# A change to a kernel

A Trainium2 kernel in raw Bass. Each change is traced through the code before it is run; then its result is given, and at the end why.

## The inputs

From the reference program:

~~~python
D_MODEL = 1024
BATCH = 1
SEQ = 256
DEPTH = 1
EPS = 1e-6
CHUNK = 64
GLA_HEADS = 4
GLA_DK = 128
GLA_DV = 256
GLA_QK = GLA_HEADS * GLA_DK
GLA_V = GLA_HEADS * GLA_DV
GLA_GATE_RANK = 16
GLA_GATE_TEMP = 16.0
RET_HEADS = 4
RET_DK = 256
RET_DV = 512
RET_QK = RET_HEADS * RET_DK
RET_V = RET_HEADS * RET_DV
ROPE_BASE = 10000.0
IN_SPLITS = (GLA_QK, GLA_QK, GLA_V, GLA_V, GLA_GATE_RANK, RET_QK, RET_QK, RET_V, RET_V, D_MODEL, D_MODEL)
D_IN = sum(IN_SPLITS)
N_GROUPS = 4
EXPERTS_PER_GROUP = 8
N_EXPERTS = N_GROUPS * EXPERTS_PER_GROUP
TOP_K_IN_GROUP = 2
EXPERT_HIDDEN = 512
EXPERT_BLOCK = 128
DEPTH_2 = 2
N_MIXERS = 2
N_HGRN_LAYERS = (DEPTH_2 + 1) // 2
N_MLA_LAYERS = DEPTH_2 // 2
RMS_EPS = 1e-6
HGRN_EXPAND = 128
HGRN_HEADS = D_MODEL // HGRN_EXPAND
HGRN_VDIM = D_MODEL // HGRN_HEADS
HGRN_CHUNK = 64
MLA_HEADS = D_MODEL // 128
MLA_NOPE = 128
MLA_ROPE = 64
MLA_QK_HEAD = MLA_NOPE + MLA_ROPE
MLA_V_HEAD = 128
MLA_Q_LORA = D_MODEL // 4
ROPE_THETA = 10000.0
def setup_inputs(seed=0):
    out = dict(first_inputs(seed))
    for name, value in second_inputs(seed + 1).items():
        if name != "x":
            out[name + "_2"] = value
    return out
def setup_inputs(seed=0):
    import zlib
    import numpy as np
    out = dict(_drawn_inputs(seed))
    spreads = {}
    factors = {'gla_norm_w': 2.866,
     'router_group_b': 2.753,
     'router_expert_b': 3.168,
     'norm_mix_2': 3.07,
     'norm_ffn_2': 2.961,
     'hgrn_out_norm_2': 4.305,
     'mla_q_a_norm_2': 8.0,
     'mla_kv_a_norm_2': 8.0,
     'mla_q_norm_2': 8.0,
     'mla_k_norm_2': 8.0,
     'ffn_conv_b_2': 5.889}
    for name, (base, spread) in spreads.items():
        noise = np.random.default_rng([zlib.crc32(name.encode()), seed]).standard_normal(out[name].shape)
        drawn = base * np.exp(spread * noise) if base else spread * noise
        out[name] = __import__('jax').numpy.asarray(drawn.astype(out[name].dtype))
    for name, factor in factors.items():
        out[name] = (out[name] * factor).astype(out[name].dtype)
    return out
~~~

## The kernel

This version passes the check below. Parts that the changes do not touch are left out, as marked.

~~~python
from contextlib import ExitStack
import numpy as np
import concourse.bass as bass
from concourse import mybir
F32 = mybir.dt.float32
F32R = mybir.dt.float32r
I32 = mybir.dt.int32
U32 = mybir.dt.uint32
U8 = mybir.dt.uint8
ALU = mybir.AluOpType
ACT = mybir.ActivationFunctionType
AX = mybir.AxisListType
P = 128
T = 256
D = 1024
# ... lines 16 to 22 left out
NE = 32
CAP = 32
# ... lines 25 to 32 left out
NPRM = _at
CCOL = {}
# ... lines 35 to 38 left out
    CCOL[_name], CWIDTH[_name] = _at, _n
    _at += _n
NCST = _at
# ... lines 42 to 45 left out
    def inc(self, *key, by=1):
        self.n += by
        self.value[key] = self.n
        return self.sem, by
    def mark(self, *key):
        self.value[key] = self.n
    def got(self, *key):
        return self.sem, self.value.get(key)
# ... lines 54 to 56 left out
    def wait_ge(self, sem, value):
        if self.passed.get(sem.name, 0) < value:
            self.passed[sem.name] = value
            self.engine.wait_ge(sem, value)
# ... lines 61 to 95 left out
    def wait_ge(self, sem, value):
        pass
    def then_inc(self, sem, value):
        return self
# ... lines 100 to 104 left out
        self.ap, self.taken = ap, []
# ... lines 106 to 109 left out
    for _ in range(n):
        yield
def program(nc, io, out):
    with ExitStack() as ctx:
        signals = []
        def new(name):
            signals.append(Signal(ctx.enter_context(nc.semaphore(name))))
            return signals[-1]
        banks_ps = [ctx.enter_context(nc.psum_tensor(f"bank{i}", [P, 512], F32)) for i in range(8)]
        build = layout(nc, io, out, new, banks_ps)
        quiet = Rehearsal()
        before, fallback, after = build(quiet, quiet, quiet, quiet, quiet)
# ... lines 122 to 127 left out
        before, fallback, after = build(*engines)
# ... lines 129 to 131 left out
        with nc.If(most > CAP):
            fallback()
        nc.end_ifs()
        for e, k in zip(engines, kept):
# ... lines 136 to 142 stand in the diff
        return nc.alloc_sbuf_tensor_at(f"{name}_{made[0]}", list(shape), dt, offset=offset)
    class Room:
        def __init__(self, place, limit):
            self.place, self.limit = place, limit
        def skip(self, nbytes):
            o = self.place
            self.place += (nbytes + 31) // 32 * 32
            assert self.place <= self.limit, (self.place, self.limit)
            return o
        def new(self, shape, dt=F32, name="t"):
            return at(self.skip(int(np.prod(shape[1:])) * (1 if dt is U8 else 4)), shape, dt, name)
    fixed = Room(base, top)
    H = fixed.new([P, 2, D], F32, "H")
    xh_at = fixed.place
# ... lines 157 to 162 left out
    prm, cst = fixed.new([P, NPRM], F32, "prm"), fixed.new([P, NCST], F32, "cst")
# ... lines 164 to 166 left out
    region = fixed.place
# ... lines 168 to 171 left out
    def C(name, p=P):
        return cst[0:p, CCOL[name]:CCOL[name] + CWIDTH[name]]
    def PR(name, i, n=1):
        return prm[:, PCOL[name] + i:PCOL[name] + i + n]
    ident = C("ident")
    tiles, units = [], []
    def cols(K, src, c0, n=256):
# ... lines 179 to 209 left out
    for o, n, cut in ((o_rv, 8, halves_k), (o_rg, 8, halves_c), (o_ma, 4, halves_c), (o_mb, 4, halves_c)):
# ... lines 211 to 219 left out
    N1, TILES1 = len(units), len(tiles)
# ... lines 221 to 243 left out
    for c0, n in ((256, 256), (512, 64), (0, 256)):
# ... lines 245 to 262 left out
    gla_at = m.place
    gq, gk, gv = m.new([P, 4 * T]), m.new([P, 4 * T]), m.new([P, 2, D])
    sig_at = m.place
# ... lines 266 to 275 left out
    RH, RL = at(rv_at, [P, 16, T], F32R, "RH"), at(gla_at, [P, 16, T], F32R, "RL")
# ... lines 277 to 279 left out
    tmp2 = at(m.place, [P, 4, T], F32, "tmp2")
# ... lines 281 to 283 left out
    rows, rows2, vm = m.new([8, T]), m.new([8, T]), m.new([P, 2, 16])
    gup, gd = at(rg_at, [16, 512], F32, "gup"), at(rg_at + 2048, [16, T], F32, "gd")
# ... lines 286 to 315 stand in the diff
    fx = at(us_at + 8 * 8192, [P, 8, T], F32, "fx")
    fh, ft = at(us_at + 9 * 8192, [P, 4, T], F32, "fh"), at(us_at + 9 * 8192 + 4096, [P, T], F32, "ft")
    f_slots = [n for n, o in enumerate(where) if us_at + 16384 <= o < us_at + 10 * 8192]
    w_items = []
    for e in range(NE + 1):
        w_items += [(e, 0, 0), (e, 1, 0), (e, 0, 1), (e, 1, 1)] if e < NE else []
        w_items += [(e - 1, 2, 0), (e - 1, 2, 1)] if e else []
# ... lines 323 to 329 stand in the diff
    slot_end = {s: max(n for n in range(NW) if w_slot[n] == s) for s in range(NS)}
    BRANCH = 13
    N_BRANCH = w_old.index(at_item[BRANCH, 1, 1]) + 1
    again = [max(n for n in range(N_BRANCH) if w_slot[n] == i) for i in f_slots]
    def w_view(n):
        s = wslot[w_slot[n]]
# ... lines 336 to 338 left out
    def w_source(n):
        e, j, half = w_items[n]
        if j < 2:
            return (wg, wu)[j][e, 512 * half:512 * half + 512, :].rearrange("(p four) c -> p (four c)", p=P, four=4)
        return wd[e, 256 * half:256 * half + 256, :].rearrange("(p two) c -> p (two c)", p=P, two=2)
    def w_used(n):
        e, j, half = w_items[n]
        return ("gu", e, half) if j < 2 else ("dn", e, half)
    m = Room(region, end2)
    OH2, OL2 = m.new([P, 8, T], F32R, "OH2"), m.new([P, 8, T], F32R, "OL2")
# ... lines 349 to 355 stand in the diff
    trigs = at(tr_end, [P, 2, 4, 2, 32], F32, "trigs")
    tr_at = tr_end - 2048
    ang2, cos2, sin2, n1 = (at(tr_at + 256 * i, [P, 2, 32], F32, "ang") for i in range(4))
    ni2 = at(tr_at + 1024, [P, 2, 32], I32, "ni")
    posi, posf2 = at(tr_at + 1280, [P, 2], I32, "posi"), at(tr_at + 1312, [P, 2], F32, "posf")
# ... lines 361 to 371 left out
    CH, CL = m.new([P, 4, T], F32R), m.new([P, 4, T], F32R)
# ... lines 373 to 381 left out
    WH, WL, WU = new("w_hi_made"), new("w_lo_made"), new("w_unit_used")
# ... lines 383 to 386 left out
    MIX, GLA, RET, ANG, LB = (Trio(new, n) for n in ("mix", "gla", "ret", "angles", "lower_bound"))
    ROUTE, MOE, FALL = Trio(new, "route"), Trio(new, "experts"), Trio(new, "fallback")
# ... lines 389 to 393 left out
    def build(pe, dve, act, sp, pool):
        bank = [Bank(b) for b in banks_ps]
        b_ = [b.ap for b in bank]
        at_hi, at_lo, at_tile, at_warm = [0], [0], [0], [0]
        def sp_tile():
            j = at_tile[0]
            at_tile[0] += 1
            dst, src, _ = tiles[j]
            if j >= TILES1 + 2 or 2 <= j < TILES1:
                sp.wait_ge(*WH.got(tiles[j - 2][2]))
                sp.wait_ge(*WL.got(tiles[j - 2][2]))
            elif j >= TILES1:
                sp.wait_ge(*MOE.pe.got(*w_used(slot_end[W_RAW[j % 2]])))
            sp.dma_start(dst, src).then_inc(*RAW[j % 2].inc(j, by=16))
        def act_split(upto):
            while at_hi[0] < min(upto, len(units)):
                u = at_hi[0]
                at_hi[0] += 1
                t, v = units[u]
                act.wait_ge(*RAW[t % 2].got(t))
                if u >= N1 + 6 or 4 <= u < N1:
                    act.wait_ge(*WU.got(u - (4 if u < N1 else 6)))
                elif u >= N1 + 4:
                    act.wait_ge(*MOE.pe.got("dn", NE - 1, 1))
                elif u >= N1:
                    act.wait_ge(*MOE.pe.got(*w_used(slot_end[W_HI[(u - N1) // 2]])))
                act.activation(hi_of(u), v, ACT.Copy).then_inc(*WH.inc(u))
# ... lines 421 to 460 left out
        def pe_tile(u, n, b, kt, xh, xl, ready, taken, sides=(), half=False):
# ... lines 462 to 477 left out
        def pe_wide(u, b, kt, n, xh, xl, ready, taken, sides=()):
# ... lines 479 to 496 left out
        def act_warm(func):
            n = at_warm[0]
            at_warm[0] += 1
            act.wait_ge(*EPSV.got("eps"))
            if n:
                act.wait_ge(*WARM.got(n - 1))
            act.activation(warmed[:, 0:1], epst[:, 0:1], func).then_inc(*WARM.inc(n))
        def act_norm(i, xs, wname, w0, after, between=None):
# ... lines 505 to 514 left out
        def act_norm_out(i, xs, src, wname, w0, between=None):
            S = NORM
            for c in range(4):
                act.activation(xs[:, 1, 256 * c:256 * c + 256], src[:, 1, 256 * c:256 * c + 256], ACT.Copy,
                               scale=st[:, 1:2]).then_inc(*S.act.inc(i, "x", c))
# ... lines 520 to 522 left out
            for kk in range(0, 8, 2):
                act.wait_ge(*S.pe.got(i, "t", kk))
                for j in range(2):
                    act.activation(XH[:, kk + j, :], b_[kk // 2][:, j * T:(j + 1) * T], ACT.Copy,
                                   scale=PR(wname, w0 + kk + j)).then_inc(*S.act.inc(i, "h", kk + j))
        def dve_norm(i, xs, wname, w0, after, between=None):
# ... lines 529 to 588 left out
        def pe_scores(X, nh, lv, kl, ql, of_level):
            for h0 in range(0, nh, 2):
# ... lines 591 to 593 left out
                for g in range(4):
                    c0 = (2 * h0 + g) * P
# ... lines 596 to 724 left out
        def act_rstd(X, n, src, sq, width, row, b, after, hold=()):
# ... lines 726 to 973 left out
        def sp_before():
            sp.dma_start(H[:, :, :], io["x"].rearrange("b (t p) d -> p (b t) d", p=P)).then_inc(*LD["x"].inc(by=16))
            sp.dma_start(cst[:, :], io["cst"]).then_inc(*LD["cst"].inc(by=16))
            sp_tile()
            sp.dma_start(prm[:, :], io["prm"]).then_inc(*LD["prm"].inc(by=16))
            sp.dma_start(gup[:, :], io["gla_gk_up"].rearrange("l r c -> (l r) c")).then_inc(*LD["gup"].inc(by=16))
            sp.dma_start(pos[:, :], io["positions"].to_broadcast([P, T])).then_inc(*LD["pos"].inc(by=16))
            sp_tile()
# ... lines 982 to 1016 stand in the diff
                sp.wait_ge(*MOE.pe.got(*w_used(w_old[n])))
            sp.dma_start(w_place(n), w_source(n)).then_inc(*WS[w_slot[n]].inc(n, by=16))
# ... lines 1019 to 1078 left out
        def act_mixer():
# ... lines 1080 to 1085 left out
            def keep(t, dst, func, name, i, scale=1.0):
                act.wait_ge(*WU.got(2 * t))
                act.activation(dst[:, 2 * i:2 * i + 2, :], b_[t % 4][:, :].rearrange("p (j n) -> p j n", j=2), func,
                               scale=scale).then_inc(*MIX.act.inc(name, i))
# ... lines 1090 to 1107 left out
            for i in range(8):
                act_wide(2 * t - 1, 2, sides)
                act.wait_ge(*WU.got(2 * t))
                for t_ in range(2):
                    act.activation(rv[:, t_, 256 * i:256 * i + 256], b_[t % 4][:, t_ * 256:t_ * 256 + 256], ACT.Copy,
                                   accum_out=vm[:, t_, i:i + 1]).then_inc(*MIX.act.inc("rv", i, t_))
# ... lines 1114 to 1121 left out
                    act.wait_ge(*GLA.dve.got("OL", 3))
                    keep(t, dst, ACT.Sigmoid, name, i)
                    t += 1
# ... lines 1125 to 1147 stand in the diff
            dve.memset(epst[:, :], EPS).then_inc(*EPSV.inc("eps"))
            dve_norm(0, xs1, "norm_mix_w", 0, [(LD["x"], ())], lambda: dve_split(1))
            dve_tile(0, 1, 2)
            sides = [dve_gla(), dve_angles()]
            def rotary(t, dst, name, h):
                x1, x2 = b_[t % 4][:, 0:T], b_[t % 4][:, T:2 * T]
                dve.wait_ge(*WU.got(2 * t))
# ... lines 1155 to 1193 left out
            for i in range(8):
                dve_split(re_unit(t, i) + 3)
                dve.wait_ge(*WU.got(re_unit(t, i)))
# ... lines 1197 to 1205 left out
            dve.wait_ge(*RET.act.got("RH", 3))
            dve.wait_ge(*RET.dve.got("RL", 3))
            dve.tensor_tensor(rw[:, :, :], rwv, gain, ALU.mult).then_inc(*ROUTE.dve.inc("rw"))
            dve.memset(g8[:, :, :], -3e38).then_inc(*ROUTE.dve.inc("g8"))
            for i in range(4):
                dve_split(min(2 * t - 1 + 4, N1))
                dve.wait_ge(*WU.got(2 * t))
                n, new_h = (256, b_[t % 4].rearrange("p (t n) -> p t n", t=2)) if i < 3 else (128, b_[t % 4].rearrange("p (t n) -> p t n", t=2))
                for c in range(256 // n):
                    hs = H[:, :, 256 * i + n * c:256 * i + n * c + n]
# ... lines 1216 to 1222 stand in the diff
            return 4 + n % 2
        def pe_turn(i):
            b = bank[4 + i % 2]
            for s, key in b.taken:
                pe.wait_ge(*s.got(*key))
            pe.wait_ge(*LD["cst"].got())
            for j in range(2):
                k = 2 * i + j
                pe.wait_ge(*MIX.dve.got("half" if (i, j) == (3, 0) else "H", i))
                for t in range(2):
                    done = pe.transpose(b.ap[:, j * T + t * P:j * T + t * P + P], H[:, t, k * P:(k + 1) * P], ident)
            done.then_inc(*ROUTE.pe.inc("turned", i))
            b.taken = [(ROUTE.act, ("XT", i))]
        def pe_logits(i):
# ... lines 1237 to 1240 left out
            pe.wait_ge(*ROUTE.dve.got("rw"))
            pe.wait_ge(*ROUTE.act.got("XT", i))
# ... lines 1243 to 1245 left out
            if i == 3:
                done.then_inc(*ROUTE.pe.inc("logits"))
                bank[6].taken = bank[7].taken = [(ROUTE.dve, ("lg", 1))]
        def pe_route():
# ... lines 1250 to 1255 left out
            pe.wait_ge(*ROUTE.act.got("tri"))
            pe.wait_ge(*ROUTE.dve.got("chosen"))
            ltri, ones = tri[:, 0:P], tri[:, P:2 * P]
            pe.matmul(b.ap[:, 0:NE], ltri, chosen[:, 0, :], start=True, stop=True)
            pe.matmul(b.ap[:, NE:2 * NE], ones, chosen[:, 0, :], start=True, stop=False)
            pe.matmul(b.ap[:, NE:2 * NE], ltri, chosen[:, 1, :], start=False, stop=True).then_inc(*ROUTE.pe.inc("ranks"))
# ... lines 1262 to 1265 left out
            pe.matmul(b.ap[:, 0:NE], ones, chosen[:, 0, :], start=True, stop=False)
            pe.matmul(b.ap[:, 0:NE], ones, chosen[:, 1, :], start=False, stop=True).then_inc(*ROUTE.pe.inc("counts"))
            b.taken = [(ROUTE.dve, ("most",))]
# ... lines 1269 to 1275 stand in the diff
            act.activation(XT[:, 2 * i:2 * i + 2, :], b_[4 + i % 2].rearrange("p (j n) -> p j n", j=2), ACT.Copy).then_inc(*ROUTE.act.inc("XT", i))
        def act_route():
            R = ROUTE.act
            act_squares(3, [0])
            act_turned(3)
            act.wait_ge(*ROUTE.dve.got("sum"))
            act.wait_ge(*EPSV.got("eps"))
            act.activation(st[:, 32:34], st[:, 48:50], ACT.Sqrt, bias=epst[:, 0:1], scale=1.0 / D).then_inc(*R.inc("root"))
            act.wait_ge(*ROUTE.dve.got("rstd"))
            act.wait_ge(*WU.got(N1 - 1))
            for q in range(2):
                for t in range(2):
                    part = slice(512 * q, 512 * q + 512)
                    act.activation(uP[:, t, part].rearrange("t (four p) -> t four p", four=4),
                                   H[:, t, part].rearrange("t (p four) -> t four p", four=4), ACT.Copy,
                                   scale=st[:, t:t + 1]).then_inc(*R.inc("uP", q, t))
            act_warm(ACT.Exp)
            act.wait_ge(*ROUTE.dve.got("-max"))
            for i in range(2):
# ... lines 1295 to 1313 stand in the diff
            dve.tensor_reduce(st[:, 48:50], st[:, 40:48].rearrange("p (t i) -> p t i", t=2), AX.X, ALU.add).then_inc(*R.inc("sum"))
            dve.wait_ge(*ROUTE.act.got("root"))
            dve.reciprocal(st[:, 0:2], st[:, 32:34]).then_inc(*R.inc("rstd"))
            dve.wait_ge(*R.got("rstd"))
            dve.wait_ge(*ROUTE.pe.got("logits"))
# ... lines 1319 to 1349 left out
            iota = C("iota")[:, 0:NE].rearrange("p (a n) -> p a n", a=1).to_broadcast([P, 2, NE])
# ... lines 1351 to 1353 left out
            dve.tensor_tensor(chosen[:, :, :], mt[:, :, :], oh[:, :, :], ALU.add).then_inc(*R.inc("chosen"))
            dve.tensor_tensor(wk[:, :, 2:3], e8[:, :, 1:2], e8[:, :, 0:1], ALU.subtract).then_inc(*R.inc("second-first"))
            dve.wait_ge(*R.got("chosen"))
            dve.wait_ge(*ROUTE.pe.got("ranks"))
            rk3 = b_[2][:, 0:2 * NE].rearrange("p (a n) -> p a n", a=2)
            dve.scalar_tensor_tensor(rk_[:, :, :], rk3, 1.0, chosen[:, :, :], ALU.add, ALU.mult).then_inc(*R.inc("rank"))
            one_hot(0)
            one_hot(1)
            dve.wait_ge(*ROUTE.pe.got("counts"))
# ... lines 1363 to 1365 left out
            dve.wait_ge(*ROUTE.act.got("ratio"))
            dve.tensor_scalar(wk[:, :, 4:5], wk[:, :, 3:4], 1.0, None, ALU.add).then_inc(*R.inc("w1"))
            dve.wait_ge(*R.got("w1"))
            dve.tensor_tensor(wk[:, :, 4:5], wk[:, :, 4:5], wk[:, :, 1:2], ALU.mult).then_inc(*R.inc("w2"))
            dve.wait_ge(*R.got("w2"))
            dve.reciprocal(wk[:, :, 5:6], wk[:, :, 4:5]).then_inc(*R.inc("w3"))
            dve.wait_ge(*R.got("w3"))
            dve.tensor_tensor(wk[:, :, 6:7], wk[:, :, 5:6], wk[:, :, 3:4], ALU.mult).then_inc(*R.inc("w4"))
            dve.tensor_tensor(wt[:, :, :], oh[:, :, :], wk[:, :, 5:6].to_broadcast([P, 2, NE]), ALU.mult).then_inc(*R.inc("wt1"))
            dve.wait_ge(*R.got("wt1"))
            dve.tensor_tensor(em[:, :, :], mt[:, :, :], wk[:, :, 6:7].to_broadcast([P, 2, NE]), ALU.mult).then_inc(*R.inc("wt2"))
            dve.wait_ge(*R.got("wt2"))
# ... lines 1378 to 1421 stand in the diff
                    if k == 3:
                        mid()
                b.taken = [(M.dve, ("hid", e))]
            def weights_of(p_):
# ... lines 1426 to 1432 stand in the diff
                b.taken = [(M.act, ("sw", p_))]
            def turn_hid(e):
                b = bank[2]
                for s, key in b.taken:
                    pe.wait_ge(*s.got(*key))
                pe.wait_ge(*M.dve.got("hid", e))
# ... lines 1439 to 1443 left out
            def down(e):
# ... lines 1445 to 1447 left out
                pe.wait_ge(*M.dve.got("hidT", e))
                for c in range(4):
                    n = at_item[e, 2, c // 2]
                    pe.wait_ge(*WS[w_slot[n]].got(n))
                    for j in range(4):
                        done = pe.matmul(b.ap[32 * j:32 * j + 32, 0:256], hidT[e % 2][:, c % 2, c // 2, :],
                                         w_view(n)[:, c % 2, 256 * j:256 * j + 256], start=(c == 0), stop=(c == 3))
                    if c % 2:
# ... lines 1456 to 1462 stand in the diff
                for t_ in range(2):
                    for j in range(2):
# ... lines 1465 to 1487 stand in the diff
                if e >= 1:
                    down(e - 1)
            turn_hid(NE - 1)
            down(NE - 1)
            combine(NE // 4 - 1)
            yield
# ... lines 1494 to 1519 stand in the diff
                    act.wait_ge(*M.dve.got("hid", e - 1))
                act.wait_ge(*M.pe.got("gu", e, 1))
                act.activation(sg[64:128, :], b_[e % 2][0:64, 0:256], ACT.Silu).then_inc(*M.act.inc("sg", e))
                if e == BRANCH:
                    yield
                if e == NE - 1:
                    act_warm(ACT.Sqrt)
                if e >= 1:
                    down(e - 1)
            down(NE - 1)
# ... lines 1530 to 1544 stand in the diff
                dve.wait_ge(*M.pe.got("turned", e))
# ... lines 1546 to 1557 stand in the diff
                        n = 2 * t_ + j
                        hs = H[:, t_, 512 * j:512 * j + 512]
                        if p_:
                            dve.wait_ge(*M.dve.got("H", p_ - 1, n))
                        dve.wait_ge(*M.pe.got("sum", p_, n))
                        dve.tensor_tensor(hs, hs, b_[c_bank(p_, n)][:, :], ALU.add).then_inc(*M.dve.inc("H", p_, n))
                        if last:
                            dve.wait_ge(*LD["wrow"].got())
                            dve.wait_ge(*M.dve.got("H", p_, n))
                            dve.tensor_tensor(gained[:, t_, 512 * j:512 * j + 512], hs, wrow[:, 512 * j:512 * j + 512],
                                              ALU.mult).then_inc(*last.dve.inc("G", t_, j))
            dve.wait_ge(*ROUTE.act.got("uP", 1, 1))
# ... lines 1570 to 1579 stand in the diff
                dve.tensor_tensor(hid[e % 2][:, :], sg[64:128, :], b_[e % 2][64:128, 0:256], ALU.mult).then_inc(*M.dve.inc("hid", e))
                if e == BRANCH:
# ... lines 1582 to 1590 left out
        def sp_fallback():
            F = FALL
            sp.wait_ge(*MOE.dve.got("hid", BRANCH))
            for n in again:
                sp.wait_ge(*WS[w_slot[n]].got(n))
            for e in range(NE):
                for j, (w, kk) in enumerate(((wg, 8), (wu, 8), (wd, 4))):
                    if e:
                        sp.wait_ge(*(F.pe.got("gu", e - 1, 3) if j < 2 else F.pe.got("dn", e - 1, 3)))
# ... lines 1600 to 1700 left out
            dve.tensor_tensor(st[:, 30:32], st[:, 8:12:2], st[:, 9:12:2], ALU.add).then_inc(*S.dve.inc("sum"))
# ... lines 1702 to 1705 left out
        def act_first_out():
# ... lines 1707 to 1711 left out
            for t in range(2):
                act.wait_ge(*NORM.dve.got(3, "x", 3))
                act.activation(H[:, t, :], gained[:, t, :], ACT.Copy, scale=st[:, 4 + t:5 + t]).then_inc(*S.act.inc("H", t))
# ... lines 1715 to 1730 left out
            pool.memset(QE_[:, :], 0.0).then_inc(*CLEAR.inc("Q"))
            pool.memset(KE_[:, :], 0.0).then_inc(*CLEAR.inc("K"))
# ... lines 1733 to 1739 stand in the diff
            sp.wait_ge(*HG.dve.got("H", 3))
            sp.dma_start(posi[:, :], io["pos2"]).then_inc(*LD["pos2"].inc(by=16))
            while at_tile[0] < len(tiles):
                sp_tile()
# ... lines 1744 to 1882 left out
                dve.tensor_tensor(hs, hs, b_[i].rearrange("p (t n) -> p t n", t=2), ALU.add).then_inc(*HG.dve.inc("H", i))
# ... lines 1884 to 2006 left out
                    dve.tensor_tensor(hs, hs, b_[4 + 2 * t + c][:, :], ALU.add).then_inc(*F.dve.inc("H", t, c))
# ... lines 2008 to 2127 left out
        def act_mla(after):
# ... lines 2129 to 2135 left out
            def latent_norm(j):
                act.wait_ge(*X.dve.got("sq", sq_latent(j, 1)))
                act.activation(cs2[:, 8 + 2 * j:10 + 2 * j], cs2[:, 2 * j:2 * j + 2], ACT.Sqrt, bias=epst[:, 0:1],
                               scale=1.0 / 256).then_inc(*X.act.inc("croot", j))
                act.wait_ge(*X.dve.got("crstd", j))
                act.activation(cn[:, 1, 256 * j:256 * j + 256], cc[:, 1, 256 * j:256 * j + 256], ACT.Copy,
                               scale=cs2[:, 13 + 2 * j:14 + 2 * j]).then_inc(*X.act.inc("cn", j))
            def turn_latent(j):
                act.wait_ge(*X.pe.got("cT", j))
                for k in range(2):
                    act.activation(CH[:, 2 * j + k, :], b_[T_BANK[j]][:, k * T:(k + 1) * T], ACT.Copy,
                                   scale=PR(("q_a", "kv_a")[j], k)).then_inc(*X.act.inc("CH", j, k))
# ... lines 2148 to 2162 left out
            def k_scale(i):
                act.wait_ge(*X.dve.got("ksum", i))
                act.activation(rr[:, 1, :, 4 * i:4 * i + 4], ss[:, 1, :, 4 * i:4 * i + 4], ACT.Sqrt, bias=epst[:, 0:1],
                               scale=1.0 / 192).then_inc(*X.act.inc("kroot", i))
# ... lines 2167 to 2174 left out
            def q_scale(i):
                act.wait_ge(*X.dve.got("sq", sq_heads("q", i, 1, 1) + 1))
                act.activation(rr[:, 0, :, 4 * i:4 * i + 4], ss[:, 0, :, 4 * i:4 * i + 4], ACT.Sqrt, bias=epst[:, 0:1],
                               scale=1.0 / 192).then_inc(*X.act.inc("qroot", i))
# ... lines 2179 to 2231 left out
        def dve_mla(after):
# ... lines 2233 to 2308 left out
            def score(h):
                s, m, mx, parts = ps[h % 3], C("maskb"), 4 * h, ((0, P), (P, 384))
# ... lines 2311 to 2357 left out
                dve.tensor_tensor(hs, hs, b_[i].rearrange("p (t n) -> p t n", t=2), ALU.add).then_inc(*X.dve.inc("H", i))
# ... lines 2359 to 2402 left out
def constants():
# ... lines 2404 to 2417 left out
    cst = np.concatenate([np.asarray(c[n], np.float32) for n in CCOL], 1)
# ... lines 2419 to 2434 left out
def kernel(**inputs):
# ... lines 2436 to 2442 left out
    parts = {"norm_mix_w": columns(g["norm_mix_w"]), "norm_ffn_w": columns(g["norm_ffn_w"]),
# ... lines 2444 to 2450 left out
    arrays = {n: np.ascontiguousarray(g[n]) for n in INS}
    arrays["prm"] = np.ascontiguousarray(np.concatenate([parts[n] for n in PCOL], 1))
# ... lines 2453 to 2459 stand in the diff
        io[n] = nc.dram_tensor(f"in_{n}_dram", a.shape, mybir.dt.from_np(a.dtype), kind="ExternalInput").ap()
    out = nc.dram_tensor("out_0_dram", (1, T, D), F32, kind="ExternalOutput").ap()
# ... lines 2462 to 2464 left out
~~~

## The check

Each version is built for the chip and then run in the instruction-level simulator with its race detector on. The run must end, and the outputs must be finite and agree with the reference within bounds. A version can fail by a data race, a semaphore race, a deadlock, NaN or inf, wrong values, a read of memory that it has not written, or a refusal by the build. The simulator fills memory that was never written with NaN and refuses most reads of bytes that still belong to an earlier tile.

## Change 1, to the kernel above

~~~diff
--- before.py
+++ after.py
@@ -136,7 +136,7 @@
             e.passed = k
         after()
 def layout(nc, io, out, new, banks_ps):
-    base, top = 16512, nc.sbuf_usable_end
+    low, base, top = 1152, 16512, nc.sbuf_usable_end
     made = [0]
     def at(offset, shape, dt=F32, name="t"):
         made[0] += 1
@@ -286,30 +286,29 @@
     xs1 = at(rv_at, [P, 2, D], F32, "xs")
     pos, posf = at(rv_at + 12288, [P, T], I32, "pos"), at(rv_at + 13312, [P, T], F32, "posf")
     wide = at(region, [P, len(LEVELS), P], F32, "wide")
-    m = Room(region, sig_at)
-    uP = m.new([P, 2, D], F32, "uP")
-    xg_at = m.place
-    xg = [m.new([P, 8, 4 * CAP], F32, "xg") for _ in range(2)]
-    wrow = at(xg_at, [P, D], F32, "wrow")
-    squared = at(m.place, [P, 2, 4, 256], F32, "squared")
-    outp = [m.new([P, D], F32, "outp") for _ in range(2)]
-    hq = [m.new([P, 2, 4, CAP], F32, "hq") for _ in range(2)]
-    sw = [m.new([P, T], F32, "sw") for _ in range(2)]
+    m = Room(region, gla_at)
+    uP, outp = m.new([P, 2, D], F32, "uP"), m.new([P, D], F32, "outp")
+    xg = [m.new([P, 8, 2 * CAP], F32, "xg") for _ in range(2)]
+    wrow = at(region, [P, D], F32, "wrow")
+    m = Room(low + 8192, base)
+    squared = at(m.place, [P, 7, 256], F32, "squared")
+    hq, sw = [m.new([P, 2, 2, CAP], F32, "hq") for _ in range(2)], m.new([P, T], F32, "sw")
     gw = [m.new([P, 2, 4, CAP], F32, "gw") for _ in range(2)]
-    hid = [m.new([2 * CAP, 256], F32, "hid") for _ in range(2)]
+    sg, hid = m.new([P, 256], F32, "sg"), [m.new([2 * CAP, 256], F32, "hid") for _ in range(2)]
     m = Room(sig_at + 11 * 8192, top)
-    sg, hidT = m.new([P, 256], F32, "sg"), [m.new([P, 2, 2, CAP], F32, "hidT") for _ in range(2)]
+    hidT = [m.new([P, 2, 2, CAP], F32, "hidT") for _ in range(2)]
     rw, tri = m.new([P, 8, 36], F32, "rw"), m.new([P, 2 * P], F32R, "tri")
-    chosen = m.new([P, 2, NE], F32R, "chosen")
+    chosen, squared7 = m.new([P, 2, NE], F32R, "chosen"), m.new([P, 256], F32, "squared")
     lg, em, wt, mt, rk_, rest = (m.new([P, 2, n]) for n in (36, NE, NE, NE, NE, NE))
     g8, gi, e8, ei, eif, oh, p4, wk = (m.new([P, 2, 8], F32), m.new([P, 2, 8], U32), m.new([P, 2, 8]),
                                        m.new([P, 2, 8], U32), m.new([P, 2, 8]), m.new([P, 2, NE]), m.new([P, 2, 8]),
                                        m.new([P, 2, 16]))
     XT = at(xh_at, [P, 8, T], F32, "XT")
     us_at = sig_at
-    where = [us_at + 8192 * i for i in (2, 3, 4, 8, 9, 10)] + [xh_at + 8192] + [us_at + 8192 * i for i in (5, 6, 7, 0, 1)]
+    where = [low] + [us_at + 8192 * i for i in (2, 3, 4, 8, 9, 10)] + [xh_at + 8192]
+    where += [us_at + 8192 * i for i in (5, 6, 7)] + [gla_at, gla_at + 8192] + [us_at + 8192 * i for i in (0, 1)]
     where += [raw_at + 8192, raw_at] + [split_at + 8192 * i for i in (1, 3, 0, 2)] + [xh_at]
-    W_RAW, W_HI, W_LO = (13, 12), (16, 14), (17, 15)
+    W_RAW, W_HI, W_LO = (16, 15), (19, 17), (20, 18)
     wslot = [at(o, [P, 2048], F32, "wu") for o in where]
     wg, wu, wd = (io[n].rearrange("l e k c -> (l e) k c") for n in ("expert_w_gate", "expert_w_up", "expert_w_down"))
     wbuf = [at(us_at + 16384 + 16384 * i, [P, 4096], F32, "wf") for i in range(3)]
@@ -323,7 +322,7 @@
     NW, NS = len(w_items), len(wslot)
     w_slot, w_old = list(range(NS)), [None] * NS
     for n in range(NW):
-        if len(w_slot) < NW and not (NW - len(w_slot) <= 13 and 12 <= w_slot[n] < 18):
+        if len(w_slot) < NW and not (NW - len(w_slot) <= 13 and 15 <= w_slot[n] < 21):
             w_slot.append(w_slot[n])
             w_old.append(n)
     at_item = {item: n for n, item in enumerate(w_items)}
@@ -349,7 +348,7 @@
     q_, k_, c_ = m.new([P, 8, T]), m.new([P, 8, T]), m.new([P, 8 * T])
     E_, QE_, KE_ = m.new([P, 8 * T]), m.new([P, 8 * T]), m.new([P, 8 * T])
     xs3 = at(m.place, [P, 2, D], F32, "xs3")
-    gained = at(region, [P, 2, D], F32, "gained")
+    gained = at(gla_at, [P, 2, D], F32, "gained")
     v_, g_, S_, o_ = m.new([P, 2, D]), m.new([P, 8, T]), m.new([P, 8, 3, P]), m.new([P, 8, T])
     tmps, rowss = [m.new([P, 4, T]) for _ in range(2)], [m.new([8, T]) for _ in range(2)]
     tr_end = end2 - 2048
@@ -982,35 +981,39 @@
             sp.dma_start(wide[:, :, :], io["msk"].rearrange("p (l i) -> p l i", i=P)).then_inc(*LD["msk"].inc(by=16))
             sp.dma_start(Sr[:, :, :, :], io["dec"].rearrange("p (h a i) -> p h a i", h=4, a=3)).then_inc(*LD["dec"].inc(by=16))
             while at_tile[0] < 49:
+                if at_tile[0] == 40:
+                    sp_weights(0)
                 sp_tile()
             sp.wait_ge(*GLA.act.got("OH", 3))
             sp.wait_ge(*GLA.dve.got("OL", 3))
             sp.wait_ge(*RET.act.got("RH", 3))
             sp.wait_ge(*RET.dve.got("RL", 3))
-            for n in range(7):
-                if n == 6:
+            for n in range(1, 8):
+                if n == 7:
                     sp.wait_ge(*WU.got(2 * 44))
                 sp_weights(n)
                 sp_tile()
             while at_tile[0] < TILES1 - 1:
                 sp_tile()
             sp.wait_ge(*WU.got(2 * 56))
-            for n in range(7, 10):
+            sp_weights(8)
+            sp_weights(9)
+            sp_tile()
+            for n in range(10, 13):
                 sp_weights(n)
-            sp_tile()
             sp.wait_ge(*MIX.act.got("OH", 7))
             sp.wait_ge(*MIX.dve.got("OL", 7))
-            sp_weights(10)
-            sp_weights(11)
-            for n in (12, 13):
-                sp.wait_ge(*WH.got(tiles[TILES1 - 14 + n][2]))
-                sp.wait_ge(*WL.got(tiles[TILES1 - 14 + n][2]))
+            sp_weights(13)
+            sp_weights(14)
+            for n in (15, 16):
+                sp.wait_ge(*WH.got(tiles[TILES1 - 17 + n][2]))
+                sp.wait_ge(*WL.got(tiles[TILES1 - 17 + n][2]))
                 sp_weights(n)
-            for n in range(14, 18):
-                sp.wait_ge(*WU.got(N1 - (2 if n < 16 else 1)))
+            for n in range(17, 21):
+                sp.wait_ge(*WU.got(N1 - (2 if n < 19 else 1)))
                 sp_weights(n)
             sp.wait_ge(*ROUTE.pe.got("logits"))
-            for n in range(18, N_BRANCH):
+            for n in range(21, N_BRANCH):
                 sp_weights(n)
         def sp_weights(n):
             if w_old[n] is not None:
@@ -1125,23 +1128,22 @@
             for i in range(4):
                 act_tile(2 * t - 1, 2, 2, sides)
                 t += 1
+            act.wait_ge(*RET.act.got("RH", 3))
+            act.wait_ge(*RET.dve.got("RL", 3))
+            act.activation(tri[:, :], cst[:, CCOL["ltri"]:CCOL["ltri"] + 2 * P], ACT.Copy).then_inc(*ROUTE.act.inc("tri"))
+            act_warm(ACT.Sqrt)
             for i in range(8):
                 act_split(re_unit(t, i) + 3)
                 act.wait_ge(*MIX.dve.got("merged", i))
                 act.wait_ge(*WU.got(96))
                 act.activation(OH[:, i, :], sig_a[:, i, :], ACT.Copy).then_inc(*MIX.act.inc("OH", i))
                 t += 1
-            act_split(2 * t + 1)
-            act.wait_ge(*RET.act.got("RH", 3))
-            act.wait_ge(*RET.dve.got("RL", 3))
-            act.activation(tri[:, :], cst[:, CCOL["ltri"]:CCOL["ltri"] + 2 * P], ACT.Copy).then_inc(*ROUTE.act.inc("tri"))
-            act_warm(ACT.Sqrt)
             for i in range(4):
                 act_split(min(2 * t - 1 + 4, N1))
+                if i >= 2:
+                    act_turned(i - 2)
                 if i >= 1:
                     act_squares(i - 1, range(2))
-                if i >= 2:
-                    act_turned(i - 2)
                 t += 1
             act_turned(2)
         def dve_mixer():
@@ -1216,7 +1218,7 @@
                     done = dve.tensor_tensor(hs, hs, new_h[:, :, n * c:n * c + n], ALU.add)
                     done.then_inc(*MIX.dve.inc("half" if n * c + n < 256 else "H", i))
                 t += 1
-        X_ORDER = [(0, 0), (0, 1), (0, 2), (0, 3)] + [(e // 4 + 1, e % 4) for e in range(NE - 4)]
+        X_ORDER = [(0, 0), (0, 1)] + [(e // 2 + 1, e % 2) for e in range(NE - 2)]
         x_bank = {key: 6 + n % 2 for n, key in enumerate(X_ORDER)}
         def c_bank(p_, j=None):
             n = (5 * p_ - 4 if p_ else 0) if j is None else 5 * p_ + 2 + j
@@ -1269,7 +1271,7 @@
         def act_squares(i, blocks):
             act.wait_ge(*MIX.dve.got("H", i))
             for t in blocks:
-                act.activation(squared[:, t, i, :], H[:, t, 256 * i:256 * i + 256], ACT.Square,
+                act.activation(squared[:, 2 * i + t, :], H[:, t, 256 * i:256 * i + 256], ACT.Square,
                                accum_out=st[:, 40 + 4 * t + i:41 + 4 * t + i]).then_inc(*ROUTE.act.inc("sq", i, t))
         def act_turned(i):
             act.wait_ge(*ROUTE.pe.got("turned", i))
@@ -1295,19 +1297,19 @@
                 act.activation(p4[:, i, 0:4], g8[:, i, 0:4], ACT.Exp, bias=wk[:, i, 0:1], accum_out=wk[:, i, 1:2]).then_inc(*R.inc("sum", i))
             act.wait_ge(*ROUTE.dve.got("second-first"))
             act.activation(wk[:, :, 3:4], wk[:, :, 2:3], ACT.Exp).then_inc(*R.inc("ratio"))
-        def one_hot(p_):
-            if p_ >= 2:
-                dve.wait_ge(*MOE.pe.got("x", p_ - 2, 3))
-                dve.wait_ge(*MOE.dve.got("gw", p_ - 2))
-            io_ = C("iota")[:, 1:CAP + 1].rearrange("p (o a n) -> p o a n", a=1, o=1).to_broadcast([P, 2, 4, CAP])
-            of = rk_[:, :, 4 * p_:4 * p_ + 4].rearrange("p t (n a) -> p t n a", a=1).to_broadcast([P, 2, 4, CAP])
+        def one_hot(r):
+            if r >= 2:
+                dve.wait_ge(*MOE.pe.got("x", r - 2, 1))
+                dve.wait_ge(*MOE.dve.got("gw", r - 2))
+            io_ = C("iota")[:, 1:CAP + 1].rearrange("p (o a n) -> p o a n", a=1, o=1).to_broadcast([P, 2, 2, CAP])
+            of = rk_[:, :, 2 * r:2 * r + 2].rearrange("p t (n a) -> p t n a", a=1).to_broadcast([P, 2, 2, CAP])
             dve.wait_ge(*ROUTE.dve.got("rank"))
-            dve.tensor_tensor(hq[p_ % 2][:, :, :, :], io_, of, ALU.is_equal).then_inc(*MOE.dve.inc("hq", p_))
+            dve.tensor_tensor(hq[r % 2][:, :, :, :], io_, of, ALU.is_equal).then_inc(*MOE.dve.inc("hq", r))
         def dve_route():
             R = ROUTE.dve
             dve.wait_ge(*R.got("g8"))
             dve.wait_ge(*MIX.dve.got("H", 3))
-            dve.scalar_tensor_tensor(squared[:, 1, 3, :], H[:, 1, 768:1024], 1.0, H[:, 1, 768:1024], ALU.mult, ALU.mult,
+            dve.scalar_tensor_tensor(squared7[:, :], H[:, 1, 768:1024], 1.0, H[:, 1, 768:1024], ALU.mult, ALU.mult,
                                      accum_out=st[:, 47:48]).then_inc(*R.inc("sq"))
             dve.wait_ge(*R.got("sq"))
             dve.wait_ge(*ROUTE.act.got("sq", 3, 0))
@@ -1378,44 +1380,42 @@
             dve.tensor_tensor(wt[:, :, :], wt[:, :, :], em[:, :, :], ALU.add).then_inc(*R.inc("wt"))
             dve.wait_ge(*R.got("wt"))
             dve.scalar_tensor_tensor(rest[:, :, :], rk_[:, :, :], float(CAP + 1), wt[:, :, :], ALU.is_ge, ALU.mult).then_inc(*R.inc("rest"))
-        def pe_gather(q, parts):
-            for d2 in parts:
-                b = bank[x_bank[q, d2]]
-                for s, key in b.taken:
-                    pe.wait_ge(*s.got(*key))
-                pe.wait_ge(*MOE.dve.got("hq", q))
+        def pe_gather(r, half):
+            b = bank[x_bank[r, half]]
+            for s, key in b.taken:
+                pe.wait_ge(*s.got(*key))
+            pe.wait_ge(*MOE.dve.got("hq", r))
+            for i in range(2):
+                pe.wait_ge(*ROUTE.act.got("uP", half, i))
+            for j in range(4):
+                d = 4 * half + j
                 for i in range(2):
-                    pe.wait_ge(*ROUTE.act.got("uP", d2 // 2, i))
-                for j in range(2):
-                    d = 2 * d2 + j
-                    for i in range(2):
-                        done = pe.matmul(b.ap[:, j * P:(j + 1) * P], uP[:, i, d * P:(d + 1) * P],
-                                         hq[q % 2][:, i, :, :].rearrange("p n c -> p (n c)"), start=(i == 0), stop=(i == 1))
-                done.then_inc(*MOE.pe.inc("x", q, d2))
-                b.taken = [(MOE.act, ("x", q, 2 * d2 + 1))]
-        def act_gather(q, parts):
-            for d2 in parts:
-                if q >= 2:
-                    act.wait_ge(*MOE.pe.got("gu", 4 * q - 5, 1))
-                act.wait_ge(*MOE.pe.got("x", q, d2))
-                for j in range(2):
-                    d = 2 * d2 + j
-                    act.activation(xg[q % 2][:, d, :], b_[x_bank[q, d2]][:, j * P:(j + 1) * P], ACT.Copy,
-                                   scale=PR("norm_ffn_x", d)).then_inc(*MOE.act.inc("x", q, d))
+                    done = pe.matmul(b.ap[:, 64 * j:64 * j + 64], uP[:, i, d * P:(d + 1) * P],
+                                     hq[r % 2][:, i, :, :].rearrange("p n c -> p (n c)"), start=(i == 0), stop=(i == 1))
+            done.then_inc(*MOE.pe.inc("x", r, half))
+            b.taken = [(MOE.act, ("x", r, 4 * half + 3))]
+        def act_gather(r, half):
+            if r >= 2:
+                act.wait_ge(*MOE.pe.got("gu", 2 * r - 3, 1))
+            act.wait_ge(*MOE.pe.got("x", r, half))
+            for j in range(4):
+                d = 4 * half + j
+                act.activation(xg[r % 2][:, d, :], b_[x_bank[r, half]][:, 64 * j:64 * j + 64], ACT.Copy,
+                               scale=PR("norm_ffn_x", d)).then_inc(*MOE.act.inc("x", r, d))
         def pe_experts():
             M = MOE
             def gate_up(e, mid):
-                q, c0 = e // 4, (e % 4) * CAP
+                r, c0 = e // 2, (e % 2) * CAP
                 b = bank[e % 2]
                 for s, key in b.taken:
                     pe.wait_ge(*s.got(*key))
                 for k in range(8):
                     half = k // 4
-                    pe.wait_ge(*M.act.got("x", q, k))
+                    pe.wait_ge(*M.act.got("x", r, k))
                     for j in range(4):
                         n = at_item[e, j // 2, half]
                         pe.wait_ge(*WS[w_slot[n]].got(n))
-                        done = pe.matmul(b.ap[32 * j:32 * j + 32, 0:256], xg[q % 2][:, k, c0:c0 + CAP],
+                        done = pe.matmul(b.ap[32 * j:32 * j + 32, 0:256], xg[r % 2][:, k, c0:c0 + CAP],
                                          w_view(n)[:, k % 4, 256 * (j % 2):256 * (j % 2) + 256], start=(k == 0), stop=(k == 7))
                     if k % 4 == 3:
                         done.then_inc(*M.pe.inc("gu", e, half))
@@ -1426,7 +1426,7 @@
                 i, b = p_ % 2, bank[c_bank(p_)]
                 for s, key in b.taken:
                     pe.wait_ge(*s.got(*key))
-                pe.wait_ge(*M.dve.got("gw", p_))
+                pe.wait_ge(*M.dve.got("gw", 2 * p_ + 1))
                 for t in range(2):
                     done = pe.transpose(b.ap[:, t * P:(t + 1) * P], gw[i][:, t, :, :].rearrange("p n c -> p (n c)"), ident)
                 done.then_inc(*M.pe.inc("gw", p_))
@@ -1456,7 +1456,6 @@
                         done.then_inc(*M.pe.inc("dn", e, c // 2))
                 b.taken = [(M.act, ("out", e, 1)), (M.dve, ("out", e, 3))]
             def combine(p_):
-                i = p_ % 2
                 pe.wait_ge(*M.act.got("sw", p_))
                 pe.wait_ge(*M.act.got("out", 4 * p_ + 3, 1))
                 pe.wait_ge(*M.dve.got("out", 4 * p_ + 3, 3))
@@ -1465,23 +1464,23 @@
                         b = bank[c_bank(p_, 2 * t_ + j)]
                         for s, key in b.taken:
                             pe.wait_ge(*s.got(*key))
-                        pe.matmul(b.ap[:, :], sw[i][:, t_ * P:t_ * P + P], outp[i][:, 512 * j:512 * j + 512], start=True,
+                        pe.matmul(b.ap[:, :], sw[:, t_ * P:t_ * P + P], outp[:, 512 * j:512 * j + 512], start=True,
                                   stop=True).then_inc(*M.pe.inc("sum", p_, 2 * t_ + j))
                         b.taken = [(M.dve, ("H", p_, 2 * t_ + j))]
-            pe_gather(0, range(2))
+            pe_gather(0, 0)
             for e in range(NE):
-                if 0 < e < NE - 4:
-                    pe_gather(e // 4 + 1, [e % 4])
+                if 0 < e < NE - 2:
+                    pe_gather(e // 2 + 1, e % 2)
                 def mid():
                     if e == 0:
-                        pe_gather(0, (2, 3))
-                        pe_gather(1, [0])
+                        pe_gather(0, 1)
+                        pe_gather(1, 0)
                     if e >= 1:
                         turn_hid(e - 1)
                     if e % 4 == 2:
                         weights_of(e // 4)
-                        if e >= 6:
-                            combine(e // 4 - 1)
+                    if e % 4 == 1 and e >= 5:
+                        combine(e // 4 - 1)
                 gate_up(e, mid)
                 if e == BRANCH:
                     yield
@@ -1494,26 +1493,25 @@
         def act_experts():
             M = MOE
             def weights_of(p_):
-                if p_ >= 2:
-                    act.wait_ge(*M.pe.got("sum", p_ - 2, 3))
+                if p_:
+                    act.wait_ge(*M.pe.got("sum", p_ - 1, 3))
                 act.wait_ge(*M.pe.got("gw", p_))
-                act.activation(sw[p_ % 2][:, :], b_[c_bank(p_)][:, 0:T], ACT.Copy).then_inc(*M.act.inc("sw", p_))
+                act.activation(sw[:, :], b_[c_bank(p_)][:, 0:T], ACT.Copy).then_inc(*M.act.inc("sw", p_))
             def down(e):
                 i, p_ = e % 4, e // 4
-                o = outp[p_ % 2]
-                if p_ >= 2:
-                    act.wait_ge(*M.pe.got("sum", p_ - 2, 3))
+                if p_:
+                    act.wait_ge(*M.pe.got("sum", p_ - 1, 3))
                 act.wait_ge(*M.pe.got("dn", e, 1))
                 for j in range(2):
-                    act.activation(o[32 * i:32 * i + 32, 256 * j:256 * j + 256], b_[3][32 * j:32 * j + 32, 0:256],
+                    act.activation(outp[32 * i:32 * i + 32, 256 * j:256 * j + 256], b_[3][32 * j:32 * j + 32, 0:256],
                                    ACT.Copy).then_inc(*M.act.inc("out", e, j))
-            act_gather(0, range(2))
+            act_gather(0, 0)
             for e in range(NE):
-                if 0 < e < NE - 4:
-                    act_gather(e // 4 + 1, [e % 4])
+                if 0 < e < NE - 2:
+                    act_gather(e // 2 + 1, e % 2)
                 if e == 0:
-                    act_gather(0, (2, 3))
-                    act_gather(1, [0])
+                    act_gather(0, 1)
+                    act_gather(1, 0)
                 if e % 4 == 2:
                     weights_of(e // 4)
                 if e >= 1:
@@ -1530,15 +1528,17 @@
             yield
         def dve_experts():
             M = MOE
-            def weights_of(p_):
-                w4 = wt[:, :, 4 * p_:4 * p_ + 4].rearrange("p a (n o) -> p a n o", o=1).to_broadcast([P, 2, 4, CAP])
+            def weights_of(r):
+                p_ = r // 2
+                w2 = wt[:, :, 2 * r:2 * r + 2].rearrange("p a (n o) -> p a n o", o=1).to_broadcast([P, 2, 2, CAP])
                 dve.wait_ge(*ROUTE.dve.got("wt"))
-                dve.wait_ge(*MOE.dve.got("hq", p_))
+                dve.wait_ge(*MOE.dve.got("hq", r))
                 if p_ >= 2:
                     dve.wait_ge(*M.pe.got("gw", p_ - 2))
-                dve.tensor_tensor(gw[p_ % 2][:, :, :, :], hq[p_ % 2][:, :, :, :], w4, ALU.mult).then_inc(*M.dve.inc("gw", p_))
-                if p_ + 2 < NE // 4:
-                    one_hot(p_ + 2)
+                dve.tensor_tensor(gw[p_ % 2][:, :, 2 * (r % 2):2 * (r % 2) + 2, :], hq[r % 2][:, :, :, :], w2,
+                                  ALU.mult).then_inc(*M.dve.inc("gw", r))
+                if r + 2 < NE // 2:
+                    one_hot(r + 2)
             def turn_hid(e):
                 if e >= 2:
                     dve.wait_ge(*M.pe.got("dn", e - 2, 1))
@@ -1546,12 +1546,11 @@
                 dve.tensor_copy(hidT[e % 2][:, :, :, :], b_[2][:, 0:4 * CAP].rearrange("p (c h n) -> p c h n", c=2, h=2)).then_inc(*M.dve.inc("hidT", e))
             def down(e):
                 i, p_ = e % 4, e // 4
-                o = outp[p_ % 2]
-                if p_ >= 2:
-                    dve.wait_ge(*M.pe.got("sum", p_ - 2, 3))
+                if p_:
+                    dve.wait_ge(*M.pe.got("sum", p_ - 1, 3))
                 dve.wait_ge(*M.pe.got("dn", e, 1))
                 for j in (2, 3):
-                    dve.tensor_copy(o[32 * i:32 * i + 32, 256 * j:256 * j + 256], b_[3][32 * j:32 * j + 32, 0:256]).then_inc(*M.dve.inc("out", e, j))
+                    dve.tensor_copy(outp[32 * i:32 * i + 32, 256 * j:256 * j + 256], b_[3][32 * j:32 * j + 32, 0:256]).then_inc(*M.dve.inc("out", e, j))
             def combine(p_, last=None):
                 for t_ in range(2):
                     for j in range(2):
@@ -1570,10 +1569,10 @@
             for e in range(NE):
                 if e >= 1:
                     turn_hid(e - 1)
-                if e % 4 == 2:
-                    weights_of(e // 4)
-                    if e >= 6:
-                        combine(e // 4 - 1)
+                if e % 2 == 1:
+                    weights_of(e // 2)
+                if e % 4 == 1 and e >= 5:
+                    combine(e // 4 - 1)
                 if e >= 2:
                     dve.wait_ge(*M.pe.got("turned", e - 2))
                 dve.wait_ge(*M.act.got("sg", e))
@@ -1733,7 +1732,7 @@
         def sp_after():
             for n in range(N_BRANCH, NW):
                 sp_weights(n)
-            sp.wait_ge(*MOE.pe.got("gu", 27, 1))
+            sp.wait_ge(*MOE.pe.got("x", NE // 2 - 1, 1))
             sp.dma_start(wrow[:, :], io["prm2"]).then_inc(*LD["wrow"].inc(by=16))
             while at_tile[0] < TILES1 + 24:
                 sp_tile()
@@ -2453,7 +2452,7 @@
     arrays["prm2"] = np.ascontiguousarray(row(g["norm_final_w"]))
     arrays["pos2"] = np.ascontiguousarray(g["positions_2"].reshape(2, P).T)
     arrays["cst"], arrays["msk"], arrays["dec"] = constants()
-    nc = bacc.Bacc("TRN2", target_bir_lowering=False, num_devices=1)
+    nc = bacc.Bacc("TRN2", target_bir_lowering=False, num_devices=1, dynamic_dma_scratch_size=1024)
     io, launch = {}, {}
     for n, a in arrays.items():
         launch[f"in_{n}_dram"] = a
~~~

### Trace

1. Hunks in order.
- Layout: `low` = 1152 is added.
- Rooms: `uP`, one `outp` and two `xg` of `[P, 8, 64]` sit below `gla_at`; `squared`, `hq`, one `sw`, `gw`, `sg`, `hid` go to low+8192..16512; `squared7` is new; `wrow` moves to `region`.
- `where` gains three slots (low, `gla_at`, `gla_at + 8192`); `W_RAW`, `W_HI`, `W_LO` are renumbered, and so is the tail test.
- `gained` moves to `gla_at`.
- `sp_before`: item 0 goes out at tile 40, later loads shift.
- `act_mixer`: `tri` and the Sqrt warm-up come earlier; squares and turned swap.
- `X_ORDER`, `one_hot`, `pe_gather`, `act_gather`, `gate_up` go from groups of four experts to pairs.
- `pe_experts`: `weights_of` waits for "gw" 2p+1; `combine` moves to e % 4 == 1.
- `act_experts`, `dve_experts`: single `sw`/`outp` waits; DVE weights at e % 2 == 1.
- `sp_after`: the `wrow` wait. Last, `dynamic_dma_scratch_size=1024`.

2. Space in the low room. It runs from 9344 to 16512, which is 7168 bytes. `squared` takes 7*256*4 = 7168. The others take hq 2*512, sw 1024, gw 2*1024, sg 1024, hid 2*1024 = 7168. Both end exactly at 16512, and `assert self.place <= self.limit` holds. The first slot is 1152..9344, below the room. 1152 is 128+1024 just as 16512 is 128+16384, which fits the smaller scratch. Pool DMAs, if any, stand in lines left out.

3. Room below `gla_at`. It needs 8192 + 4096 + 2*2048 = 16384. The old layout took 8192 + 8192 + 8192 + 4*2048 = 32768 below `sig_at`, and gq, gk, gv take 4096+4096+8192 = 16384 of that. So at least 16384 remain before `gla_at`, and it fits.

4. Does `squared` get overwritten while it is live? Indices are 2*i+t: 0..5 for i = 0..2, and 6 for `act_squares(3, [0])`. DVE writes `squared7` for the eighth. `hq` over `squared` is written by DVE in `one_hot(0)`, after `dve.wait_ge(*ROUTE.act.got("sq", 3, 0))`. That wait covers all seven ACT writes, since the ACT counter grows in queue order.

5. Slots. There are now 22. Index 15 is raw+8192 and 16 is raw, so `(16, 15)` is right; 17..20 are split 1, 3, 0, 2, so `(19, 17)` and `(20, 18)` keep the old addresses. `NW` = 192. The tail test starts at length 179: n = 157..168 supply slots 3..14, 169..174 (slots 15..20) are skipped, and 175 supplies slot 21. Thirteen appends reach 192.

6. Are slots 11 and 12, over `RL`, loaded too soon? They follow `sp.wait_ge(*WU.got(2 * 56))`. In the old code that wait stood directly before the us 5..7 loads. The printed lines do not show which unit last reads `RL`, so this stays unproved, with no fault visible.

7. `gained` at `gla_at` lies on slot 11, whose last item is 187 = 4+6*30+3, (31, 1, 1). DVE writes `gained` only after "sum" 7, which PE issues after `gate_up(31)`. The later second-layer buffers over the same bytes are partly in lines left out. `wrow` over `uP` waits for "x" (15, 1), the last gather.

8. Gather order. PE runs (0,0), then in mid of e=0 (0,1) and (1,0), e=1 (1,1), e=2 (2,0), ..., e=29 (15,1). `X_ORDER` gives the same list, so banks 6 and 7 alternate with `b.taken` following. Output is 4*64 = 256 columns, and each j closes its two-matmul group before the next starts, so a cleared written-bit never breaks an open sum.

9. Single `outp`. `down(4)` on ACT waits for "sum" (0, 3). PE issues it in mid of e=5, before its own `down(4)`; ACT reaches `down(4)` at its e=5 after `out` (3, 1) at its e=4. No cycle by itself.

10. Who makes "gw" 2p+1, and when? DVE: `if e % 2 == 1: weights_of(e // 2)`. So e=1 makes "gw" 0 and e=3 makes "gw" 1. The loop follows the `uP` wait directly, with no earlier call to `weights_of`.

11. Who waits? PE at e=2: `gate_up(2, mid)` reaches k = 3, increments "gu" (2, 0), then runs `mid()`. `turn_hid(1)` passes once DVE has hid 1. Next `if e % 4 == 2: weights_of(e // 4)` calls `weights_of(0)`, which begins with `pe.wait_ge(*M.dve.got("gw", 2 * p_ + 1))`, that is "gw" 1. PE stops there, before k = 4..7.

12. Can DVE reach e=3 without PE? At e=2 DVE does `turn_hid(1)`, whose "turned" 1 PE has given. No weights are made at e=2. Then comes `dve.wait_ge(*M.act.got("sg", e))` with e=2. ACT gives sg 2 only after `act.wait_ge(*M.pe.got("gu", e, 1))`, which PE increments after k = 7. ACT in fact stops sooner, in its own `weights_of(0)`, on `M.pe.got("gw", p_)`, which PE gives behind the blocked wait.

13. Could the counter pass another way? "gw" 1 is recorded as the DVE counter value at its place in program order, behind "hid" 2. `Signal` increases one count per increment, and DVE cannot issue past its wait (its queue is strict FIFO, as the Trainium skill states under TensorE queue depths). Nothing but DVE's own increments raises that count. The cycle is PE waits on DVE gw 1, DVE on ACT sg 2, ACT on PE gw 0 and gu (2, 1). The old code made gw 0 on DVE at e=2 before waiting for sg 2, so it had no such cycle.

14. The remaining places. In the tail, `one_hot(r + 2)` waits for "x" (r, 1): r=0 at DVE e=1 needs (0,1), issued in mid of e=0. Bank order gw0, sum0, gw1 differs from the old one, but `b.taken` travels with PE's program order. Neither alters step 13.

15. Weighing: the cycle needs no timing luck and arises at the third expert on every schedule. The unproved overlaps in steps 6 and 7 are only possible faults, and that of step 7 lies after the cycle. The run is forecast to stop with PE, ACT and DVE waiting on one another.

Verdict before the run: it deadlocks (chance of passing: 3 in 100).

### Result

The version deadlocked.

~~~text
DeadlockException: Deadlock detected!
simulate(): machine quiescent with 24 timeline(s) still parked — deadlock:
  core 0 I-10748: parked on SemWait { wait: SyncWait { sync_type: semaphore, id: 141, ant_name: Some("norm_dve"), wait_mode: sem_ge_imm, wait_value: Some(26), wait_reg: None }, receive_overhead_ns: 35 }
  core 0 I-486: parked on SemWait { wait: SyncWait { sync_type: semaphore, id: 161, ant_name: Some("experts_pe"), wait_mode: sem_ge_imm, wait_value: Some(16), wait_reg: None }, receive_overhead_ns: 0 }
  core 0 I-5657: parked on SemWait { wait: SyncWait { sync_type: semaphore, id: 162, ant_name: Some("experts_dve"), wait_mode: sem_ge_imm, wait_value: Some(15), wait_reg: None }, receive_overhead_ns: 29 }
  core 0 I-6495: parked on SemWait { wait: SyncWait { sync_type: semaphore, id: 161, ant_name: Some("experts_pe"), wait_mode: sem_ge_imm, wait_value: Some(15), wait_reg: None }, receive_overhead_ns: 8 }
  core 0 I-6640: parked on SemWait { wait: SyncWait { sync_type: semaphore, id: 163, ant_name: Some("experts_act"), wait_mode: sem_ge_imm, wait_value: Some(26), wait_reg: None }, receive_overhead_ns: 7 }
[cut]
~~~

## Trying a fix

Steps 10 to 13 found it: "experts_dve" 15 is PE's wait for "gw" 1, "experts_act" 26 is DVE's for "sg" 2, "experts_pe" 15 is ACT's for "gw" 0. Repair: produce "gw" 2p+1 by iteration 4p+2, so DVE's parity test changes. The list is cut.

~~~diff
--- before.py
+++ after.py
@@ -1570,5 +1570,5 @@
                 if e >= 1:
                     turn_hid(e - 1)
-                if e % 2 == 1:
+                if e % 2 == 0:
                     weights_of(e // 2)
                 if e % 4 == 1 and e >= 5:
~~~

DVE now makes "gw" 1 at e=2 before waiting for "sg" 2, and generally "gw" 2p+1 at 4p+2. Its `one_hot(r + 2)` waits for "x" (r, 1), which PE issues at 2r-1, or in mid of e=0 for r=0, needing nothing later from DVE. The last pair is made at e=30, in time. What remains is risk the deadlock hid: later reuse of `gained` and slots 11 and 12, partly in lines left out. Chance of passing: 77 in 100.

The patched version passed the check.

The run confirms that making "gw" 2p+1 at DVE's e=4p+2 cures the deadlock with no added wait; the patched version was not run on a chip. DVE now makes "gw" 0 and waits for "x" (0, 1) before "hid" 0. `c_bank` keeps the old order, so "gw" 0 and sum (0, 0) share bank 4 back to back, which `b.taken` keeps safe. Moving `weights_of` on PE and ACT to `e % 4 == 3` was the other place.

## Why change 1 failed

The rule comes from the code: a wait must not need an increment that lies behind the waiter's own later work. Before change 1, one DVE call at `if e % 4 == 2` made the weights of all four experts, on the trip where PE asked for them and before DVE's wait for "sg" 2. A chip would likely hang too (not run), since the Trainium skill on debugging hangs lists unsatisfiable semaphore waits as a cause.

The trace in hindsight. The trace's forecast was right. Steps 10 to 13 decided it: they placed "gw" 1 at DVE e=3 and PE's wait for it at e=2. Steps 6 and 7 rest partly on left-out lines. The patched version keeps those slot placements, so its pass settles them for the simulator only.

To carry over. When a producer is split into finer groups and a consumer waits for the last of them, compare the loop trip that makes it with the trip that needs it, and follow every wait the producer must pass in between.
